# A change to a kernel

A Trainium2 kernel in Tile. Each change is traced through the code before it is run; then its result is given, and at the end why.

## The inputs

From the reference program:

~~~python
D_MODEL = 2048
BATCH = 1
SEQ = 256
DEPTH = 2
CHUNK = 64
Q_BLOCK = 128
CONV_DIM = D_MODEL
CONV_WIDTH = 31
N_HEADS = 16
QK_NOPE = 128
QK_ROPE = 64
QK_HEAD = QK_NOPE + QK_ROPE
V_HEAD = 128
MLA_DIM = N_HEADS * V_HEAD
Q_LORA = 512
KV_LORA = 512
ROPE_THETA = 10000.0
EPS = 1e-6
IN_SIZES = (CONV_DIM, CONV_DIM, CONV_DIM, Q_LORA, KV_LORA, QK_ROPE, MLA_DIM, D_MODEL, D_MODEL)
IN_DIM = 3 * CONV_DIM + Q_LORA + KV_LORA + QK_ROPE + MLA_DIM + 2 * D_MODEL
kernel_name = "hybrid_conformer_mla_gated_merge"
_drawn_inputs = setup_inputs
def setup_inputs(seed: int = 0) -> dict:
    key = jax.random.key(seed)
    ks = jax.random.split(key, 24)
    f32 = jnp.float32
    def nrm(k, shape, scale):
        return jax.random.normal(k, shape, f32) * scale
    def gain(k, shape):
        return 1.0 + 0.02 * jax.random.normal(k, shape, f32)
    x = jax.random.normal(ks[0], (BATCH, SEQ, D_MODEL), f32)
    offsets = jax.random.randint(ks[1], (BATCH, 1), 0, 1024, dtype=jnp.int32)
    positions = offsets + jnp.arange(SEQ, dtype=jnp.int32)[None, :]
    return {
        "x": x,
        "positions": positions,
        "norm_g": gain(ks[2], (DEPTH, D_MODEL)),
        "w_in": nrm(ks[3], (DEPTH, D_MODEL, IN_DIM), D_MODEL ** -0.5),
        "conv_w": nrm(ks[4], (DEPTH, CONV_WIDTH, CONV_DIM), CONV_WIDTH ** -0.5),
        "conv_b": nrm(ks[5], (DEPTH, CONV_DIM), 0.02),
        "conv_ln_g": gain(ks[6], (DEPTH, CONV_DIM)),
        "conv_ln_b": nrm(ks[7], (DEPTH, CONV_DIM), 0.02),
        "q_a_g": gain(ks[8], (DEPTH, Q_LORA)),
        "w_uq": nrm(ks[9], (DEPTH, Q_LORA, N_HEADS * QK_HEAD), Q_LORA ** -0.5),
        "kv_a_g": gain(ks[10], (DEPTH, KV_LORA)),
        "w_ukv": nrm(ks[11], (DEPTH, KV_LORA, N_HEADS * (QK_NOPE + V_HEAD)), KV_LORA ** -0.5),
        "q_norm_g": gain(ks[12], (DEPTH, QK_HEAD)),
        "k_norm_g": gain(ks[13], (DEPTH, QK_HEAD)),
        "w_proj_conv": nrm(ks[14], (DEPTH, CONV_DIM, D_MODEL), CONV_DIM ** -0.5),
        "w_proj_mla": nrm(ks[15], (DEPTH, MLA_DIM, D_MODEL), MLA_DIM ** -0.5),
        "w_out": nrm(ks[16], (DEPTH, D_MODEL, D_MODEL), D_MODEL ** -0.5),
    }
def setup_inputs(seed=0):
    import zlib
    import numpy as np
    out = dict(_drawn_inputs(seed))
    spreads = {}
    factors = {'norm_g': 6.338,
     'conv_b': 4.653,
     'conv_ln_g': 8.0,
     'conv_ln_b': 8.0,
     'q_a_g': 8.0,
     'kv_a_g': 8.0,
     'q_norm_g': 8.0,
     'k_norm_g': 8.0}
    for name, (base, spread) in spreads.items():
        noise = np.random.default_rng([zlib.crc32(name.encode()), seed]).standard_normal(out[name].shape)
        drawn = base * np.exp(spread * noise) if base else spread * noise
        out[name] = __import__('jax').numpy.asarray(drawn.astype(out[name].dtype))
    for name, factor in factors.items():
        out[name] = (out[name] * factor).astype(out[name].dtype)
    return out
~~~

## The kernel

This version passes the check below. Parts that the changes do not touch are left out, as marked.

~~~python
from collections import deque
from contextlib import ExitStack
import numpy as np
import concourse.bass as bass
import concourse.tile as tile
from concourse import mybir
from concourse._compat import with_exitstack
from concourse.masks import make_identity
F32 = mybir.dt.float32
F32R = mybir.dt.float32r
I32 = mybir.dt.int32
AF = mybir.ActivationFunctionType
ALU = mybir.AluOpType
AX = mybir.AxisListType
PSUM = bass.MemoryType.PSUM
P = 128
T = 2
SEQ = 256
D = 2048
NCT = D // P
DEPTH = 2
CONV_W = 31
PAD = CONV_W - 1
N_HEADS = 16
NOPE = 128
ROPE = 64
HALF = ROPE // 2
QK = NOPE + ROPE
# ... lines 29 to 36 stand in the diff
O_A, O_GLU, O_CGATE = 0, D, 2 * D
O_DOWN = 3 * D
O_MGATE = O_DOWN + DOWN
# ... lines 40 to 50 stand in the diff
    pi = Fraction(
        "3.14159265358979323846264338327950288419716939937510582097494459230781640628620899"
    )
    rest, out = 1 / (2 * pi), []
    for i in range(REVOLUTION_PIECES):
        unit = Fraction(1, 1 << (12 * (i + 1)))
        n = int(rest / unit)
        out.append(float(n * unit))
        rest -= n * unit
    return out
def blocks_of_layer():
    s = {"win": [], "wuq": [], "wukv": [], "wpc": [], "wpm": [], "wo": []}
    for _, n in DOWN_BLOCKS:
        s["win"].append(n)
    s["win"] += [512] * 24
    s["wuq"] = [2 * QK] * NPAIR
    s["wukv"] = [2 * (NOPE + VH)] * NPAIR
    for w in ("wpc", "wpm", "wo"):
# ... lines 69 to 75 stand in the diff
    layer_c = pool("layer_c", 1)
    raw_p = pool("raw", 3)
    split_p = pool("split", 3)
    big = pool("big", 6)
    uv_p = pool("uv", 9)
    work = pool("work", 1)
    work2 = pool("work2", 2)
    wide_p = pool("wide", 4)
    small = pool("small", 2)
    dram = pool("dram", 1, space=bass.MemoryType.DRAM)
    acc_p = pool("acc", 4, space=PSUM)
    tp_p = pool("tp", 2, space=PSUM)
    s_p = pool("s", 1, space=PSUM)
    x1_dram = dram.tile([T, P, D], F32, name="x1_dram")
    streams = {"win": (win, 16), "wuq": (wuq, 4), "wukv": (wukv, 4), "wpc": (wpc, 16), "wpm": (wpm, 16), "wo": (wo, 16)}
    taken = {}
    pieces, splits = [], []
    def plan(layer, stream):
        ap, nk = streams[stream]
        i, at = taken.get((layer, stream), (0, 0))
        n = blocks_of_layer()[stream][i]
        mine = []
        for g in range(nk // KG):
            size = P * KG * n
            pieces.append((ap[layer, at : at + size].rearrange("(p k c) -> p k c", p=P, k=KG), n))
            at += size
            for h in range(KG // KS):
                splits.append((len(pieces) - 1, h, n))
# ... lines 104 to 118 stand in the diff
            return
        piece, h, n = splits[i]
        load(piece)
        r = loaded[piece][:, h * KS : (h + 1) * KS, :]
        hi = split_p.tile([P, KS, n], F32R, tag="hi", name=f"hi{i}")
        lo = split_p.tile([P, KS, n], F32R, tag="lo", name=f"lo{i}")
        with tc.high_priority(offset=SPLIT_SOONER):
            nc.scalar.copy(hi, r)
            nc.vector.tensor_sub(lo, r, hi.bitcast(F32))
        done[i] = hi, lo
        for a in range(1, LOAD_AHEAD + 1):
            load(piece + a)
    attn, fill = deque(), deque()
    budget = {"fill": 0.0, "rate": 0.0}
    def background():
        if attn:
            attn.popleft()()
        budget["fill"] = min(budget["fill"] + budget["rate"], 4.0)
# ... lines 137 to 146 stand in the diff
            (f[1] if isinstance(f, tuple) else f)()
    def product(planned, stat, evacuate):
        nk, n, mine = planned
        pts = [acc_p.tile([P, 512], F32, tag="acc", name=f"acc{mine[0]}_{t}") for t in range(T)]
        for j, i in enumerate(mine):
            for a in range(SPLIT_AHEAD + 1):
                split(i + a)
            hi, lo = done[i]
            for t in range(T):
                for kk in range(KS):
                    k = j * KS + kk
                    sh, sl = stat(k, t)
                    first, last = k == 0, k == nk - 1
                    nc.tensor.matmul(pts[t][:, :n], sh, hi[:, kk, :], start=first, stop=False)
                    nc.tensor.matmul(pts[t][:, :n], sh, lo[:, kk, :], start=False, stop=False)
                    nc.tensor.matmul(pts[t][:, :n], sl, hi[:, kk, :], start=False, stop=last)
# ... lines 163 to 167 left out
    def stat_of(hi, lo):
        return lambda k, t: (hi[:, k, t * P : (t + 1) * P], lo[:, k, t * P : (t + 1) * P])
    def rsqrt(y, ms):
        shape = list(ms.shape)
        t = (wide_p if shape[-1] > 8 else work).tile(shape, F32, tag="w" if shape[-1] > 8 else f"rsq{shape[-1]}", name="rsq_t")
        yi, ti = y.bitcast(I32), t.bitcast(I32)
        nc.vector.tensor_scalar(ti, ms.bitcast(I32), 1, None, op0=ALU.logical_shift_right)
        nc.vector.tensor_scalar(yi, ti, -1.0, RSQRT_SEED, op0=ALU.mult, op1=ALU.add)
        for _ in range(3):
            nc.vector.tensor_mul(t, y, y)
            nc.vector.scalar_tensor_tensor(t, t, -0.5, ms, op0=ALU.mult, op1=ALU.mult)
            nc.vector.scalar_tensor_tensor(y, t, 1.5, y, op0=ALU.add, op1=ALU.mult)
    def rms_factor(out_ap, sums, n):
        ms = small.tile(list(sums.shape), F32, tag=f"ms{sums.shape[-1]}", name="ms")
        nc.vector.tensor_scalar(ms, sums, 1.0 / n, EPS, op0=ALU.mult, op1=ALU.add)
        rsqrt(out_ap, ms)
    ident = const.tile([P, P], F32, name="ident")
# ... lines 185 to 198 stand in the diff
        n = T * HALF
        invf_t = const.tile([P, HALF], F32, name="invf_t")
        nc.gpsimd.dma_start(invf_t, invf.partition_broadcast(P))
        pos_t = const.tile([P, T], I32, name="pos_t")
        nc.gpsimd.dma_start(pos_t, pos)
        posf = const.tile([P, T], F32, name="posf")
        nc.vector.tensor_copy(posf, pos_t)
        ang = const.tile([P, T, HALF], F32, name="ang")
        for t in range(T):
            nc.vector.tensor_scalar(ang[:, t, :], invf_t, posf[:, t : t + 1], None, op0=ALU.mult)
        ah = const.tile([P, T, HALF], F32R, name="ang_hi")
        nc.vector.tensor_copy(ah, ang)
        al = const.tile([P, T, HALF], F32, name="ang_lo")
        nc.vector.tensor_sub(al, ang, ah.bitcast(F32))
        turn = const.tile([P, T, HALF], F32, name="turn")
        whole = const.tile([P, T, HALF], F32, name="whole")
        frac = const.tile([P, T, HALF], F32, name="frac")
        big_half = 1.5 * 2.0**23
        def reduce_to(dst, src, scale):
            nc.vector.tensor_scalar(whole, src, scale, big_half, op0=ALU.mult, op1=ALU.add)
            nc.vector.tensor_scalar(whole, whole, -big_half, None, op0=ALU.add)
            nc.vector.scalar_tensor_tensor(dst, src, scale, whole, op0=ALU.mult, op1=ALU.subtract)
        first = True
        for piece in revolution_pieces():
            for a in (ah.bitcast(F32), al):
                reduce_to(turn if first else frac, a, piece)
                if not first:
                    nc.vector.tensor_add(turn, turn, frac)
                first = False
        for dst, shift in ((sin2, 0.0), (cos2, 0.25)):
            nc.vector.tensor_scalar(frac, turn, shift, None, op0=ALU.add)
            reduce_to(ang, frac, 1.0)
            for h in range(2):
                nc.scalar.activation(dst[:, :, h, :], ang, AF.Sin, scale=2.0 * np.pi)
    rinv_x = const.tile([P, T], F32, name="rinv_x")
    ss_x = const.tile([P, T, 4], F32, name="ss_x")
    def sum_x():
        tot = small.tile([P, T], F32, tag="totx", name="totx")
        nc.vector.reduce_sum(tot, ss_x, axis=AX.X)
# ... lines 238 to 247 stand in the diff
        )
    def first_sums():
# ... lines 250 to 256 stand in the diff
    for l in range(DEPTH):
# ... lines 258 to 282 stand in the diff
        def down_after(down=down, qkc=qkc, ss_d=ss_d, r_d=r_d, kpe=kpe, ccq=ccq, ssq_t=ssq_t, gqk=gqk, row=row, C=C):
            for t in range(T):
                for i, (a, n) in enumerate(((0, LORA), (LORA, LORA), (2 * LORA, ROPE))):
                    junk = work.tile([P, 512], F32, tag="junk", name="junk")
                    nc.scalar.activation(junk[:, :n], down[:, t, a : a + n], AF.Square, accum_out=ss_d[:, i, t : t + 1])
            rms_factor(r_d.rearrange("p a t -> p (a t)"), ss_d[:, 0:2, :].rearrange("p a t -> p (a t)"), LORA)
            for i in range(2):
                for t in range(T):
                    d = down[:, t, i * LORA : (i + 1) * LORA]
                    nc.vector.scalar_tensor_tensor(
                        d, d, r_d[:, i, t : t + 1], row[:, i * LORA : (i + 1) * LORA], op0=ALU.mult, op1=ALU.mult
                    )
            for c in range(0, 8, 2):
                tp = tp_p.tile([P, 2, SEQ], F32, tag="tp", name="tp_d")
                for j in range(2):
                    for t in range(T):
                        nc.tensor.transpose(
                            tp[:, j, t * P : (t + 1) * P], down[:, t, (c + j) * P : (c + j + 1) * P], ident
                        )
                nc.scalar.copy(qkc[:, 0, c : c + 2, :], tp)
                nc.vector.tensor_sub(qkc[:, 1, c : c + 2, :], tp, qkc[:, 0, c : c + 2, :].bitcast(F32))
            def gained(dst, table, base):
                g = row[:, base : base + ROPE].unsqueeze(1).broadcast_to([P, T, ROPE])
                nc.vector.tensor_mul(dst, table.rearrange("p t h d -> p t (h d)"), g)
            gained(ccq, cos2, R_KR)
            gained(ssq_t, sin2, R_KR)
            ka = work.tile([P, T, ROPE], F32, tag="qa", name="ka")
            kb = work.tile([P, T, ROPE], F32, tag="qb", name="kb")
            kp = down[:, :, 2 * LORA :]
            nc.vector.tensor_mul(ka, kp, ccq)
            nc.vector.tensor_mul(kb, kp, ssq_t)
            nc.vector.tensor_sub(kpe[:, :, :HALF], ka[:, :, :HALF], kb[:, :, HALF:])
# ... lines 315 to 329 stand in the diff
            [pv[:, 1536 + i * 512 : 2048 + i * 512].rearrange("p (t h d) -> p t h d", t=T, h=2) for i in (2 * j, 2 * j + 1)]
            for j in range(2)
        ]
        o_sb = big.tile([P, N_HEADS, SEQ], F32, tag="big", name=f"o_sb{l}")
        rinv = layer_c.tile([P, T, N_HEADS], F32, tag="rinv", name="rinv")
        pairs = {}
        def pair_of(b, pairs=pairs, v_split=v_split):
# ... lines 337 to 343 stand in the diff
                )
            return pairs[b]
        def uq_evac(b, t, ps, pair_of=pair_of):
            p = pair_of(b)
            nc.scalar.copy(p["q"][:, t].rearrange("p h d -> p (h d)"), ps)
            for h in range(2):
                junk = work.tile([P, 512], F32, tag="junk", name="junk")
                nc.scalar.activation(
                    junk[:, :QK], ps[:, h * QK : (h + 1) * QK], AF.Square, accum_out=p["ss"][:, 0, t, h : h + 1]
                )
        def ukv_evac(b, t, ps, pair_of=pair_of):
            p = pair_of(b)
# ... lines 356 to 366 stand in the diff
                ss, q, k = p["ss"], p["q"], p["k"]
                nc.vector.tensor_add(ss[:, 1], ss[:, 1], ss_d[:, 2, :].unsqueeze(2).broadcast_to([P, T, 2]))
                r = small.tile([P, 2, T, 2], F32, tag="r_p", name="r_p")
                flat = lambda a: a.rearrange("p a t h -> p (a t h)")
                rms_factor(flat(r), flat(ss), QK)
                rs = small.tile([P, T, 2], F32, tag="rs_p", name="rs_p")
# ... lines 373 to 422 stand in the diff
                nc.vector.tensor_mul(nb, nb, st["rs"])
                pr = work.tile([P, 2 * P + 2 * SEQ], F32, tag="pr", name="pr")
                sums = small.tile([P, T, 2], F32, tag="sums", name="sums")
                at = 0
                st["pr"] = []
                for t, s, nkeys in ((0, s0, P), (1, s1, SEQ)):
                    for h in range(2):
                        dst = pr[:, at : at + nkeys]
                        nc.scalar.activation(
                            dst, s[:, h, :], AF.Exp,
                            bias=nb[:, t, h : h + 1], scale=st["rs"][:, t, h : h + 1],
                            accum_out=sums[:, t, h : h + 1],
                        )
                        st["pr"].append(dst)
                        at += nkeys
                nc.vector.reciprocal(rinv[:, :, 2 * b : 2 * b + 2], sums)
            def turn_p():
                pr = st["pr"]
                tp0 = tp_p.tile([P, 2, SEQ], F32, tag="tp", name="tp_p0")
                tp1 = tp_p.tile([P, 2, P], F32, tag="tp", name="tp_p1")
                for h in range(2):
                    nc.tensor.transpose(tp0[:, h, :P], pr[h], ident)
                for h in range(2):
                    nc.tensor.transpose(tp0[:, h, P:], pr[2 + h][:, :P], ident)
                for h in range(2):
                    nc.tensor.transpose(tp1[:, h, :], pr[2 + h][:, P:], ident)
                for dst, src in ((slice(0, SEQ), tp0), (slice(SEQ, SEQ + P), tp1)):
                    nc.scalar.copy(pt_h[:, :, dst], src)
                    nc.vector.tensor_sub(pt_l[:, :, dst], src, pt_h[:, :, dst].bitcast(F32))
            def values():
                o_ps = tp_p.tile([P, 2, SEQ], F32, tag="tp", name="o_ps")
                pt, v = (pt_h, pt_l), (p["vh"], p["vl"])
                for h in range(2):
                    todo = [(0, 0, 0), (1, 0, 0), (1, 1, 0), (1, 0, 1), (0, 1, 0), (0, 0, 1)]
                    for n, (kt, i, j) in enumerate(todo):
                        queries = slice(0, SEQ) if kt == 0 else slice(SEQ, SEQ + P)
                        nc.tensor.matmul(
                            o_ps[:, h, kt * P :], v[j][:, kt, h, :], pt[i][:, h, queries],
                            start=n == 0, stop=n == len(todo) - 1,
                        )
# ... lines 463 to 471 stand in the diff
        glu_tp = {}
        def glu_evac(b, t, ps, us=us, glu_tp=glu_tp):
            r = rinv_x[:, t : t + 1]
            su = wide_p.tile([P, 2, 256], F32, tag="w", name="su")
            sg, u = su[:, 0], su[:, 1]
            nc.scalar.activation(sg, ps[:, 256:], AF.Sigmoid, scale=r)
            nc.vector.scalar_tensor_tensor(u, ps[:, :256], r, sg, op0=ALU.mult, op1=ALU.mult)
            if t == 0:
                glu_tp[b] = tp_p.tile([P, 2, SEQ], F32, tag="tp", name="tp_u")
            for j in range(2):
                nc.tensor.transpose(glu_tp[b][:, j, t * P : (t + 1) * P], u[:, j * P : (j + 1) * P], ident)
            if t == T - 1:
                ut = uv_p.tile([P, 2, PAD + SEQ], F32, tag="uv", name="u_t")
                nc.gpsimd.memset(ut[:, :, :PAD], 0.0)
                nc.scalar.copy(ut[:, :, PAD:], glu_tp.pop(b))
                us[b] = ut
        def conv(b, us=us, vs=vs, s1=s1, C=C):
            def tap(k):
                if k == 0:
                    vs[b] = uv_p.tile([P, 2, PAD + SEQ], F32, tag="uv", name="v_t")
                u, v = us[b], vs[b]
                for j in range(2):
                    ct = 2 * b + j
# ... lines 495 to 505 stand in the diff
                            nc.vector.tensor_copy(s1, v[:, j, :SEQ])
                        else:
                            nc.vector.tensor_add(s1, s1, v[:, j, :SEQ])
                    us.pop(b)
# ... lines 510 to 517 stand in the diff
                mu = tp_p.tile([P, SEQ], F32, tag="tp", name="mu")
                nc.tensor.matmul(mu, ones, s1, start=True, stop=True)
                nc.vector.tensor_copy(mu_sb, mu)
            def centre(b):
                v = vs[b][:, :, :SEQ]
                nc.vector.tensor_sub(v, v, wide(mu_sb))
                if b == 0:
                    nc.scalar.activation(s2, v, AF.Square)
                else:
                    sq = wide_p.tile([P, 2, SEQ], F32, tag="w", name="sq")
                    nc.scalar.activation(sq, v, AF.Square)
                    nc.vector.tensor_add(s2, s2, sq)
            def var():
                ps = tp_p.tile([P, SEQ], F32, tag="tp", name="var")
                for j in range(2):
                    nc.tensor.matmul(ps, ones, s2[:, j, :], start=j == 0, stop=j == 1)
                nc.vector.tensor_scalar(ms, ps, EPS, None, op0=ALU.add)
                rsqrt(rstd, ms)
            def apply(b):
                v = vs[b][:, :, :SEQ]
                nc.vector.tensor_mul(v, v, wide(rstd))
                for j in range(2):
                    ct = 2 * b + j
                    nc.scalar.activation(
                        v[:, j, :], v[:, j, :], AF.Silu,
                        bias=C[:, C_LB + ct : C_LB + ct + 1], scale=C[:, C_LG + ct : C_LG + ct + 1],
                    )
            fill.append((0.8, mean))
            for b in range(8):
                fill.append((1.2, lambda b=b: centre(b)))
            fill.append((4.5, var))
            for b in range(8):
                fill.append((0.7, lambda b=b: apply(b)))
        keep = {}
        def four(evac_src, dst_hi, dst_lo, c, t):
            tp = tp_p.tile([P, 4, P], F32, tag="tp", name="tp4")
            for j in range(4):
                nc.tensor.transpose(tp[:, j, :], evac_src[:, j * P : (j + 1) * P], ident)
            sl = (slice(None), slice(4 * c, 4 * c + 4), slice(t * P, (t + 1) * P))
            nc.scalar.copy(dst_hi[sl], tp)
            nc.vector.tensor_sub(dst_lo[sl], tp, dst_hi[sl].bitcast(F32))
        def mgate_evac(c, t, ps, keep=keep, o_sb=o_sb, rinv=rinv):
            if c == 0 and t == 0:
                keep["o"] = [big.tile([P, NCT, SEQ], F32R, tag="big", name=f"oT{i}") for i in range(2)]
            g = wide_p.tile([P, 4, P], F32, tag="w", name="gate")
            heads = slice(4 * c, 4 * c + 4)
            nc.scalar.activation(g, ps.rearrange("p (h d) -> p h d", h=4), AF.Silu, scale=rinv_x[:, t : t + 1])
            nc.vector.tensor_mul(g, g, rinv[:, t, heads].unsqueeze(2).broadcast_to([P, 4, P]))
            tp = tp_p.tile([P, 4, P], F32, tag="tp", name="tp_mg")
            for j in range(4):
                nc.tensor.transpose(tp[:, j, :], g[:, j, :], ident)
            z = o_sb[:, heads, t * P : (t + 1) * P]
            nc.vector.tensor_mul(z, tp, z)
            if t == T - 1:
                hi, lo = (a[:, heads, :] for a in keep["o"])
                nc.scalar.copy(hi, o_sb[:, heads, :])
                nc.vector.tensor_sub(lo, o_sb[:, heads, :], hi.bitcast(F32))
        def gmla_evac(c, t, ps, keep=keep):
            if c == 0 and t == 0:
                keep["ym"] = big.tile([P, T, D], F32, tag="big", name="ym")
            nc.scalar.activation(keep["ym"][:, t, c * 512 : (c + 1) * 512], ps, AF.Sigmoid, scale=rinv_x[:, t : t + 1])
# ... lines 579 to 581 left out
        def gconv_evac(c, t, ps, keep=keep):
            if c == 0 and t == 0:
                keep["sc"] = big.tile([P, T, D], F32, tag="big", name="sc")
            nc.scalar.activation(keep["sc"][:, t, c * 512 : (c + 1) * 512], ps, AF.Sigmoid, scale=rinv_x[:, t : t + 1])
        def cgate_evac(c, t, ps, keep=keep, vs=vs):
            if c == 0 and t == 0:
                keep["yc"] = [big.tile([P, NCT, SEQ], F32R, tag="big", name=f"ycT{i}") for i in range(2)]
            g = wide_p.tile([P, 512], F32, tag="w", name="gate")
            nc.scalar.activation(g, ps, AF.Silu, scale=rinv_x[:, t : t + 1])
            tp = tp_p.tile([P, 4, P], F32, tag="tp", name="tp_cg")
            for j in range(4):
                nc.tensor.transpose(tp[:, j, :], g[:, j * P : (j + 1) * P], ident)
            for i in range(2):
                v = vs[2 * c + i][:, :, t * P : (t + 1) * P]
                nc.vector.tensor_mul(v, tp[:, 2 * i : 2 * i + 2, :], v)
            if t == T - 1:
                hi, lo = keep["yc"]
                for b in (2 * c, 2 * c + 1):
                    v = vs[b][:, :, :SEQ]
                    nc.scalar.copy(hi[:, 2 * b : 2 * b + 2, :], v)
                    nc.vector.tensor_sub(lo[:, 2 * b : 2 * b + 2, :], v, hi[:, 2 * b : 2 * b + 2, :].bitcast(F32))
        def pconv_evac(c, t, ps, keep=keep):
            if c == 0 and t == 0:
                keep["y"] = [big.tile([P, NCT, SEQ], F32R, tag="big", name=f"yT{i}") for i in range(2)]
            blk = slice(c * 512, (c + 1) * 512)
            g = wide_p.tile([P, 512], F32, tag="w", name="gate")
# ... lines 608 to 610 left out
        def wout_evac(c, t, ps, keep=keep, l=l, last_layer=last_layer):
            blk = slice(c * 512, (c + 1) * 512)
            xt = wide_p.tile([P, 512], F32, tag="w", name="xres")
            nc.gpsimd.dma_start(xt, (x if l == 0 else x1_dram)[t, :, blk])
            nc.vector.tensor_add(xt, ps, xt)
            if last_layer:
                nc.sync.dma_start(out[t, :, blk], xt)
                return
            nc.gpsimd.dma_start(x1_dram[t, :, blk], xt)
            if c == 0 and t == 0:
                keep["h"] = [big.tile([P, NCT, SEQ], F32R, tag="big", name=f"hT{i}") for i in range(2)]
            junk = work.tile([P, 512], F32, tag="junk", name="junk")
            nc.scalar.activation(junk, xt, AF.Square, accum_out=ss_x[:, t, c : c + 1])
            tp = tp_p.tile([P, 4, P], F32, tag="tp", name="tp_h")
            for j in range(4):
                nc.tensor.transpose(tp[:, j, :], xt[:, j * P : (j + 1) * P], ident)
# ... lines 627 to 633 stand in the diff
                    lo[:, ct, t * P : (t + 1) * P], tp[:, j, :], g, a.bitcast(F32), op0=ALU.mult, op1=ALU.subtract
                )
        for kind, i, pl in planned:
            if kind == "down":
                if l == 0 and i == 0:
                    first_sums()
                elif i == 0:
                    sum_x()
                product(pl, stat_of(h_hi, h_lo), lambda t, ps, i=i: down_evac(i, t, ps))
                if l == 0 and i == 0:
                    rope_tables()
                if i == len(DOWN_BLOCKS) - 1:
                    down_after()
            elif kind == "glu":
# ... lines 648 to 650 left out
            elif kind == "uq":
                product(pl, lambda k, t: (qkc[:, 0, k, t * P : (t + 1) * P], qkc[:, 1, k, t * P : (t + 1) * P]),
                        lambda t, ps, i=i: uq_evac(i, t, ps))
            elif kind == "ukv":
                product(pl, lambda k, t: (qkc[:, 0, 4 + k, t * P : (t + 1) * P], qkc[:, 1, 4 + k, t * P : (t + 1) * P]),
                        lambda t, ps, i=i: ukv_evac(i, t, ps))
                attention(i)
                if i == NPAIR - 1:
                    layernorm()
            elif kind == "mgate":
                budget["rate"] = 1.2
                if i == 3:
                    drain(attn)
                product(pl, stat_of(h_hi, h_lo), lambda t, ps, i=i: mgate_evac(i, t, ps))
            elif kind == "gmla":
                product(pl, stat_of(h_hi, h_lo), lambda t, ps, i=i: gmla_evac(i, t, ps))
            elif kind == "pmla":
                product(pl, stat_of(*keep["o"]), lambda t, ps, i=i: pmla_evac(i, t, ps))
            elif kind == "gconv":
                product(pl, stat_of(h_hi, h_lo), lambda t, ps, i=i: gconv_evac(i, t, ps))
            elif kind == "cgate":
# ... lines 672 to 674 left out
            elif kind == "pconv":
# ... lines 676 to 680 left out
def _blocked(w, widths):
    k, at, out = w.shape[0] // (KG * P), 0, []
    for n in widths:
        b = w[:, at : at + n].reshape(k, KG, P, n).transpose(0, 2, 1, 3)
        out.append(b.reshape(-1))
        at += n
    return np.concatenate(out)
def _columns():
    cols = [np.arange(O_DOWN, O_DOWN + DOWN)]
    for b in range(8):
        cols += [np.arange(O_A + 256 * b, O_A + 256 * (b + 1)), np.arange(O_GLU + 256 * b, O_GLU + 256 * (b + 1))]
    for o in (O_MGATE, O_GMLA, O_GCONV, O_CGATE):
        cols.append(np.arange(o, o + D))
    return np.concatenate(cols)
def _layout(inp):
    f = lambda n: np.asarray(inp[n])
    bl = blocks_of_layer()
    cols = _columns()
    x = f("x").reshape(SEQ, D)
    pc = lambda v: v.reshape(NCT, P).T
# ... lines 701 to 725 stand in the diff
        "wukv": both("w_ukv", "wukv"),
        "wpc": both("w_proj_conv", "wpc"),
        "wpm": both("w_proj_mla", "wpm"),
# ... lines 729 to 735 stand in the diff
    import concourse.bacc as _bacc
    from concourse.bass_utils import run_bass_kernel_spmd as _run
    nc = _bacc.Bacc("TRN2", target_bir_lowering=False, num_devices=1)
    arrays, args = {}, []
    for name, a in _layout(inputs).items():
        a = np.ascontiguousarray(a)
        arrays[f"in_{name}"] = a
        args.append(nc.dram_tensor(f"in_{name}", a.shape, mybir.dt.from_np(a.dtype), kind="ExternalInput").ap())
    args.append(nc.dram_tensor("out_0", (T, P, D), F32, kind="ExternalOutput").ap())
    with tile.TileContext(nc, schedule_with_timeline_sim=True) as tc:
        trunk(tc, *args)
    r = _run(nc, [arrays], core_ids=[0])
    return r.results[0]["out_0"].reshape(1, SEQ, D)
~~~

## The check

Each version is built for the chip and then run in the instruction-level simulator with its race detector on. The run must end, and the outputs must be finite and agree with the reference within bounds. A version can fail by a data race, a semaphore race, a deadlock, NaN or inf, wrong values, a read of memory that it has not written, or a refusal by the build. The simulator fills memory that was never written with NaN and refuses most reads of bytes that still belong to an earlier tile. Tile gives a tile its slot at its first write; tiles of one tag take their slots in the order in which the code first writes them, while other ready work may be reordered; a deadlock over slots is found when the kernel is built.

## Change 1, to the kernel above

~~~diff
--- before.py
+++ after.py
@@ -29,8 +29,8 @@
 VH = 128
 LORA = 512
 DOWN = 2 * LORA + ROPE
-HALF_QK = QK // 2
 NPAIR = N_HEADS // 2
+CHUNK = 64
 EPS = 1e-6
 MASKED = -3.0e38
 RSQRT_SEED = float(0x5F3759DF)
@@ -40,11 +40,12 @@
 O_GCONV = O_MGATE + D
 O_GMLA = O_GCONV + D
 DOWN_BLOCKS = ((0, 384), (384, 384), (768, 320))
-C_G, C_CB, C_LG, C_LB, C_QG, C_KG, C_CW = 0, 16, 32, 48, 64, 66, 68
+C_CB, C_LG, C_LB, C_QG, C_KG, C_CW = 0, 16, 32, 48, 49, 50
 C_N = C_CW + NCT * CONV_W
 R_QA, R_KVA, R_QR, R_KR, R_N = 0, LORA, 2 * LORA, 2 * LORA + ROPE, 2 * LORA + 2 * ROPE
 KG = 4
 KS = 2
+N_WARM = 30
 REVOLUTION_PIECES = 6
 def revolution_pieces():
     from fractions import Fraction
@@ -69,7 +70,7 @@
         s[w] = [512] * 4
     return s
 @with_exitstack
-def trunk(ctx: ExitStack, tc: tile.TileContext, xT, x, pos, win, wuq, wukv, wpc, wpm, wo, cst, rows, masks, invf, out):
+def trunk(ctx: ExitStack, tc: tile.TileContext, xT, x, g_in, pos, win, wuq, wukv, wpc, wpm, wo, cst, rows, invf, out):
     nc = tc.nc
     pool = lambda name, bufs, **kw: ctx.enter_context(tc.tile_pool(name=name, bufs=bufs, **kw))
     const = pool("const", 1)
@@ -104,15 +105,29 @@
                 mine.append(len(splits) - 1)
         taken[layer, stream] = (i + 1, at)
         return nk, n, mine
+    plans = []
+    for l in range(DEPTH):
+        order = [("down", i, "win") for i in range(len(DOWN_BLOCKS))] + [("glu", 0, "win")]
+        for b in range(NPAIR):
+            order += [("uq", b, "wuq"), ("ukv", b, "wukv")]
+            if b + 1 < 8:
+                order.append(("glu", b + 1, "win"))
+        for kind, s in (("mgate", "win"), ("gmla", "win"), ("pmla", "wpm"), ("gconv", "win"), ("cgate", "win"), ("pconv", "wpc"), ("wout", "wo")):
+            order += [(kind, i, s) for i in range(4)]
+        plans.append([(k, i, plan(l, s)) for k, i, s in order])
     loaded, done = {}, {}
     LOAD_AHEAD, SPLIT_AHEAD = 2, 2
-    SPLIT_SOONER, FILL_LATER = 100, 500
+    SPLIT_SOONER = 100
     def load(i):
         if i >= len(pieces) or i in loaded:
             return
         ap, n = pieces[i]
         t = raw_p.tile([P, KG, n], F32, tag="raw", name=f"raw{i}")
-        nc.sync.dma_start(t, ap)
+        step = KS if i == 0 else KG
+        for k in range(0, KG, step):
+            if i == 0:
+                load_x(k // step)
+            nc.sync.dma_start(t[:, k : k + step, :], ap[:, k : k + step, :])
         loaded[i] = t
     def split(i):
         if i >= len(splits) or i in done:
@@ -137,10 +152,7 @@
         while fill and budget["fill"] > 0:
             cost, f = fill.popleft()
             budget["fill"] -= cost
-            before = tc.cur_priority
-            tc.cur_priority = before + FILL_LATER
             f()
-            tc.cur_priority = before
     def drain(q):
         while q:
             f = q.popleft()
@@ -185,14 +197,18 @@
     make_identity(nc, ident)
     ones = const.tile([P, P], F32, name="ones")
     nc.vector.memset(ones, 1.0 / D)
-    consts = []
-    for l in range(DEPTH):
-        c = const.tile([P, C_N], F32, name=f"cst{l}")
-        nc.gpsimd.dma_start(c, cst[l])
-        consts.append(c)
+    ones_r = const.tile([P, P], F32R, name="ones_r")
+    nc.scalar.copy(ones_r, ones)
+    warm = tp_p.tile([P, P], F32, tag="tp", name="warm")
+    for i in range(N_WARM):
+        nc.tensor.matmul(warm, ones_r, ones_r, start=i == 0, stop=i == N_WARM - 1)
+    gains = const.tile([P, DEPTH, NCT], F32, name="gains")
+    nc.sync.dma_start(gains, g_in)
     x_in = big.tile([P, NCT, SEQ], F32, tag="big", name="x_in")
-    for g in range(4):
-        nc.scalar.dma_start(x_in[:, 4 * g : 4 * g + 4, :], xT[:, 4 * g : 4 * g + 4, :])
+    x_chunks = [(0, 2), (2, 4), (4, 8), (8, 12), (12, 16)]
+    def load_x(i):
+        a, b = x_chunks[i]
+        nc.sync.dma_start(x_in[:, a:b, :], xT[:, a:b, :])
     cos2 = const.tile([P, T, 2, HALF], F32, name="cos2")
     sin2 = const.tile([P, T, 2, HALF], F32, name="sin2")
     def rope_tables():
@@ -238,10 +254,17 @@
         rms_factor(rinv_x, tot, D)
     h_hi = big.tile([P, NCT, SEQ], F32R, tag="big", name="h_hi")
     h_lo = big.tile([P, NCT, SEQ], F32R, tag="big", name="h_lo")
-    for a in range(3):
-        load(a)
+    load(0)
+    for i in range(2, len(x_chunks)):
+        load_x(i)
+        if i < len(x_chunks) - 1:
+            load(i - 1)
+    consts = []
+    for l in range(DEPTH):
+        c = const.tile([P, C_N], F32, name=f"cst{l}")
+        consts.append(c)
     for c in range(NCT):
-        g = consts[0][:, C_G + c : C_G + c + 1]
+        g = gains[:, 0, c : c + 1]
         nc.scalar.activation(h_hi[:, c, :], x_in[:, c, :], AF.Copy, scale=g)
         nc.vector.scalar_tensor_tensor(
             h_lo[:, c, :], x_in[:, c, :], g, h_hi[:, c, :].bitcast(F32), op0=ALU.mult, op1=ALU.subtract
@@ -250,7 +273,7 @@
         for t in range(T):
             for c in range(4):
                 xt = wide_p.tile([P, 512], F32, tag="w", name="xres")
-                nc.gpsimd.dma_start(xt, x[t, :, c * 512 : (c + 1) * 512])
+                nc.sync.dma_start(xt, x[t, :, c * 512 : (c + 1) * 512])
                 junk = work.tile([P, 512], F32, tag="junk", name="junk")
                 nc.scalar.activation(junk, xt, AF.Square, accum_out=ss_x[:, t, c : c + 1])
         sum_x()
@@ -258,25 +281,19 @@
         last_layer = l == DEPTH - 1
         C = consts[l]
         col = lambda base, i=0, C=C: C[:, base + i : base + i + 1]
-        order = [("down", i, "win") for i in range(len(DOWN_BLOCKS))] + [("glu", 0, "win")]
-        for b in range(NPAIR):
-            order += [("uq", b, "wuq"), ("ukv", b, "wukv")]
-            if b + 1 < 8:
-                order.append(("glu", b + 1, "win"))
-        for kind, s in (("mgate", "win"), ("gmla", "win"), ("pmla", "wpm"), ("gconv", "win"), ("cgate", "win"), ("pconv", "wpc"), ("wout", "wo")):
-            order += [(kind, i, s) for i in range(4)]
-        planned = [(k, i, plan(l, s)) for k, i, s in order]
+        planned = plans[l]
         down_row = big.tile([P, T * DOWN + R_N], F32, tag="big", name=f"down{l}")
         down = down_row[:, : T * DOWN].rearrange("p (t n) -> p t n", t=T)
         row = down_row[:, T * DOWN :]
-        nc.gpsimd.dma_start(row, rows[l].partition_broadcast(P))
+        nc.sync.dma_start(row, rows[l].partition_broadcast(P))
+        nc.sync.dma_start(C, cst[l])
         qkc = big.tile([P, 2, 8, SEQ], F32R, tag="big", name=f"qkc{l}")
         ss_d = small.tile([P, 3, T], F32, tag="ss_d", name="ss_d")
         r_d = small.tile([P, 2, T], F32, tag="r_d", name="r_d")
         kpe = layer_c.tile([P, T, ROPE], F32, tag="kpe", name="kpe")
         ccq = layer_c.tile([P, T, ROPE], F32, tag="ccq", name="ccq")
         ssq_t = layer_c.tile([P, T, ROPE], F32, tag="ssq_t", name="ssq_t")
-        gqk = layer_c.tile([P, 2], F32, tag="gqk", name="gqk")
+        gqk = layer_c.tile([P, 1], F32, tag="gqk", name="gqk")
         def down_evac(i, t, ps, down=down):
             at, n = DOWN_BLOCKS[i]
             nc.scalar.activation(down[:, t, at : at + n], ps, AF.Copy, scale=rinv_x[:, t : t + 1])
@@ -315,15 +332,11 @@
             nc.vector.tensor_add(kpe[:, :, HALF:], kb[:, :, :HALF], ka[:, :, HALF:])
             gained(ccq, cos2, R_QR)
             gained(ssq_t, sin2, R_QR)
-            nc.vector.tensor_mul(gqk, C[:, C_QG : C_QG + 2], C[:, C_KG : C_KG + 2])
-        qk_t = big.tile([P, 4, 2, 2, SEQ], F32R, tag="big", name=f"qk_t{l}")
-        msk = wide_p.tile([P, 2, SEQ], F32, tag="w", name="msk")
-        nc.gpsimd.dma_start(msk[HALF_QK : HALF_QK + 2], masks)
-        for i in (0, 2):
-            for h in range(2):
-                nc.gpsimd.tensor_copy(
-                    qk_t[HALF_QK : HALF_QK + 2, i, 1, h, :], msk[HALF_QK : HALF_QK + 2, i // 2, :]
-                )
+            nc.vector.tensor_mul(gqk, C[:, C_QG : C_QG + 1], C[:, C_KG : C_KG + 1])
+        qk_t = big.tile([P, 13 * SEQ], F32R, tag="big", name=f"qk_t{l}")
+        nope_t = qk_t[:, : 8 * SEQ].rearrange("p (i h s) -> p i h s", i=4, h=2)
+        rope_t = qk_t[:, 8 * SEQ : 12 * SEQ].rearrange("p (i h s) -> p i h s", i=2, h=2)
+        rope_l = qk_t[:, 12 * SEQ :]
         pv = big.tile([P, 3584], F32R, tag="big", name=f"pv{l}")
         pt_h, pt_l = (pv[:, i * 768 : (i + 1) * 768].rearrange("p (h q) -> p h q", h=2) for i in range(2))
         v_split = [
@@ -337,7 +350,8 @@
             if b not in pairs:
                 pairs[b] = dict(
                     q=work2.tile([P, T, 2, QK], F32, tag="q", name="q"),
-                    k=work2.tile([P, T, 2, QK], F32, tag="k", name="k"),
+                    k=work2.tile([P, T, 2, NOPE], F32, tag="k", name="k"),
+                    r=work2.tile([P, 2, T, 2, ROPE], F32, tag="r", name="r"),
                     vh=v_split[b % 2][0],
                     vl=v_split[b % 2][1],
                     ss=small.tile([P, 2, T, 2], F32, tag="ss_p", name="ss_p"),
@@ -356,11 +370,11 @@
             v = ps.rearrange("p (h a d) -> p h a d", h=2, a=2)
             nc.scalar.copy(p["vh"][:, t], v[:, :, 1, :])
             nc.vector.tensor_sub(p["vl"][:, t], v[:, :, 1, :], p["vh"][:, t].bitcast(F32))
-            nc.scalar.copy(p["k"][:, t, :, :NOPE], v[:, :, 0, :])
+            nc.scalar.copy(p["k"][:, t], v[:, :, 0, :])
             for h in range(2):
                 junk = work.tile([P, 512], F32, tag="junk", name="junk")
                 nc.scalar.activation(junk[:, :NOPE], v[:, h, 0, :], AF.Square, accum_out=p["ss"][:, 1, t, h : h + 1])
-        def attention(b, pair_of=pair_of, ss_d=ss_d, kpe=kpe, ccq=ccq, ssq_t=ssq_t, gqk=gqk, qk_t=qk_t, o_sb=o_sb, pt_h=pt_h, pt_l=pt_l, rinv=rinv):
+        def attention(b, pair_of=pair_of, ss_d=ss_d, kpe=kpe, ccq=ccq, ssq_t=ssq_t, gqk=gqk, nope_t=nope_t, rope_t=rope_t, rope_l=rope_l, o_sb=o_sb, pt_h=pt_h, pt_l=pt_l, rinv=rinv):
             p = pair_of(b)
             st = {}
             def stats():
@@ -373,50 +387,62 @@
                 nc.vector.tensor_scalar(rs, r[:, 0], float(QK**-0.5), None, op0=ALU.mult)
                 st["rs"] = rs
                 rk = r[:, 1].unsqueeze(3)
-                nc.vector.tensor_mul(k[:, :, :, :NOPE], k[:, :, :, :NOPE], rk.broadcast_to([P, T, 2, NOPE]))
+                nc.vector.tensor_mul(k, k, rk.broadcast_to([P, T, 2, NOPE]))
                 nc.vector.tensor_mul(
-                    k[:, :, :, NOPE:], kpe.unsqueeze(2).broadcast_to([P, T, 2, ROPE]), rk.broadcast_to([P, T, 2, ROPE])
+                    p["r"][:, 1], kpe.unsqueeze(2).broadcast_to([P, T, 2, ROPE]), rk.broadcast_to([P, T, 2, ROPE])
                 )
                 qr = q[:, :, :, NOPE:]
                 qa = work.tile([P, T, 2, ROPE], F32, tag="qa", name="qa")
                 qb = work.tile([P, T, 2, ROPE], F32, tag="qb", name="qb")
                 nc.vector.tensor_mul(qa, qr, ccq.unsqueeze(2).broadcast_to([P, T, 2, ROPE]))
                 nc.vector.tensor_mul(qb, qr, ssq_t.unsqueeze(2).broadcast_to([P, T, 2, ROPE]))
+                qr = p["r"][:, 0]
                 nc.vector.tensor_sub(qr[:, :, :, :HALF], qa[:, :, :, :HALF], qb[:, :, :, HALF:])
                 nc.vector.tensor_add(qr[:, :, :, HALF:], qb[:, :, :, :HALF], qa[:, :, :, HALF:])
-            def turn(which, part):
+            halves = (slice(0, ROPE), slice(ROPE, 2 * ROPE))
+            def turn_nope(which):
                 src = p["qk"[which]]
-                lo_d, hi_d = part * HALF_QK, (part + 1) * HALF_QK
                 tp = tp_p.tile([P, 2, SEQ], F32, tag="tp", name="tp_qk")
                 for h in range(2):
                     for t in range(T):
-                        nc.tensor.transpose(tp[:HALF_QK, h, t * P : (t + 1) * P], src[:, t, h, lo_d:hi_d], ident)
-                hi, lo = qk_t[:HALF_QK, 2 * which, part], qk_t[:HALF_QK, 2 * which + 1, part]
-                s = tp[:HALF_QK]
+                        nc.tensor.transpose(tp[:, h, t * P : (t + 1) * P], src[:, t, h, :NOPE], ident)
+                hi, lo = nope_t[:, 2 * which], nope_t[:, 2 * which + 1]
                 if which == 0:
-                    g = gqk[:HALF_QK, part : part + 1]
-                    nc.scalar.activation(hi, s, AF.Copy, scale=g)
-                    nc.vector.scalar_tensor_tensor(lo, s, g, hi.bitcast(F32), op0=ALU.mult, op1=ALU.subtract)
+                    nc.scalar.activation(hi, tp, AF.Copy, scale=gqk)
+                    nc.vector.scalar_tensor_tensor(lo, tp, gqk, hi.bitcast(F32), op0=ALU.mult, op1=ALU.subtract)
                 else:
-                    nc.scalar.copy(hi, s)
-                    nc.vector.tensor_sub(lo, s, hi.bitcast(F32))
+                    nc.scalar.copy(hi, tp)
+                    nc.vector.tensor_sub(lo, tp, hi.bitcast(F32))
+            def turn_rope(which):
+                src = p["r"][:, which]
+                tp = tp_p.tile([P, SEQ], F32, tag="tp", name="tp_rope")
+                for t in range(T):
+                    nc.tensor.transpose(tp[:, t * P : (t + 1) * P], src[:, t].rearrange("p h d -> p (h d)"), ident)
+                for h in range(2):
+                    own, other = halves[h], halves[1 - h]
+                    nc.scalar.copy(rope_t[own, which, h, :], tp[own])
+                    if which == 0:
+                        nc.vector.tensor_sub(rope_t[other, 0, h, :], tp[own], rope_t[own, 0, h, :].bitcast(F32))
+                    else:
+                        nc.scalar.copy(rope_t[other, 1, h, :], tp[own])
+                        nc.vector.tensor_sub(rope_l[own], tp[own], rope_t[own, 1, h, :].bitcast(F32))
             def scores():
                 s0 = s_p.tile([P, 2, P], F32, tag="s0", name="s0")
                 s1 = s_p.tile([P, 2, SEQ], F32, tag="s1", name="s1")
                 for t, s, nkeys in ((0, s0, P), (1, s1, SEQ)):
+                    qs, ks = slice(t * P, (t + 1) * P), slice(0, nkeys)
                     for h in range(2):
-                        n = 0
-                        for part in range(2):
-                            for qi, ki in ((0, 2), (1, 2), (0, 3)):
-                                rows_n = HALF_QK + (2 if part == 1 and (qi, ki) == (0, 2) else 0)
-                                nc.tensor.matmul(
-                                    s[:, h, :],
-                                    qk_t[:rows_n, qi, part, h, t * P : (t + 1) * P],
-                                    qk_t[:rows_n, ki, part, h, :nkeys],
-                                    start=n == 0,
-                                    stop=n == 5,
-                                )
-                                n += 1
+                        own = halves[h]
+                        terms = [
+                            (rope_t[:, 0, h, qs], rope_t[:, 1, h, ks]),
+                            (nope_t[:, 0, h, qs], nope_t[:, 2, h, ks]),
+                            (nope_t[:, 0, h, qs], nope_t[:, 3, h, ks]),
+                            (nope_t[:, 1, h, qs], nope_t[:, 2, h, ks]),
+                            (rope_t[own, 0, h, qs], rope_l[own, ks]),
+                        ]
+                        for n, (qa, ka) in enumerate(terms):
+                            nc.tensor.matmul(s[:, h, :], qa, ka, start=n == 0, stop=n == len(terms) - 1)
+                    nc.vector.memset(s[:CHUNK, :, nkeys - CHUNK :], MASKED)
                 nb = small.tile([P, T, 2], F32, tag="nb", name="nb")
                 nc.vector.tensor_reduce(nb[:, 0], s0, axis=AX.X, op=ALU.max, negate=True)
                 nc.vector.tensor_reduce(nb[:, 1], s1, axis=AX.X, op=ALU.max, negate=True)
@@ -463,9 +489,9 @@
                 nc.scalar.copy(o_sb[:, 2 * b : 2 * b + 2, :], o_ps)
                 pairs.pop(b)
             attn.append(stats)
-            for which in range(2):
-                for part in range(2):
-                    attn.append(lambda which=which, part=part: turn(which, part))
+            for turn in (turn_rope, turn_nope):
+                for which in range(2):
+                    attn.append(lambda turn=turn, which=which: turn(which))
             attn.extend((scores, turn_p, values))
         us, vs = {}, {}
         s1 = layer_c.tile([P, SEQ], F32, tag="s1c", name="s1c")
@@ -495,11 +521,12 @@
                     w = C[:, C_CW + ct * CONV_W + k : C_CW + ct * CONV_W + k + 1]
                     dst, src = v[:, j, :SEQ], u[:, j, k : k + SEQ]
                     if k == 0:
-                        nc.vector.tensor_scalar(
+                        i = nc.vector.tensor_scalar(
                             dst, src, w, C[:, C_CB + ct : C_CB + ct + 1], op0=ALU.mult, op1=ALU.add
                         )
                     else:
-                        nc.vector.scalar_tensor_tensor(dst, src, w, dst, op0=ALU.mult, op1=ALU.add)
+                        i = nc.vector.scalar_tensor_tensor(dst, src, w, dst, op0=ALU.mult, op1=ALU.add)
+                    tc.keep_in_program_order(i)
                 if k == CONV_W - 1:
                     for j in range(2):
                         if b == 0 and j == 0:
@@ -510,8 +537,8 @@
             for k in range(CONV_W):
                 fill.append((0.7, lambda k=k: tap(k)))
         def layernorm(vs=vs, s1=s1, C=C):
-            s2 = work2.tile([P, 2, SEQ], F32, tag="q", name="s2")
-            stats = work2.tile([P, 3, SEQ], F32, tag="k", name="ln_stats")
+            s2 = work2.tile([P, 2, SEQ], F32, tag="k", name="s2")
+            stats = work2.tile([P, 3, SEQ], F32, tag="q", name="ln_stats")
             mu_sb, ms, rstd = (stats[:, i] for i in range(3))
             wide = lambda a: a.unsqueeze(1).broadcast_to([P, 2, SEQ])
             def mean():
@@ -627,7 +654,7 @@
             hi, lo = keep["h"]
             for j in range(4):
                 ct = 4 * c + j
-                g = consts[l + 1][:, C_G + ct : C_G + ct + 1]
+                g = gains[:, l + 1, ct : ct + 1]
                 a = hi[:, ct, t * P : (t + 1) * P]
                 nc.scalar.activation(a, tp[:, j, :], AF.Copy, scale=g)
                 nc.vector.scalar_tensor_tensor(
@@ -701,25 +728,18 @@
     cst = np.zeros((DEPTH, P, C_N), np.float32)
     rows = np.zeros((DEPTH, R_N), np.float32)
     for l in range(DEPTH):
-        for at, n in ((C_G, "norm_g"), (C_CB, "conv_b"), (C_LG, "conv_ln_g"), (C_LB, "conv_ln_b")):
+        for at, n in ((C_CB, "conv_b"), (C_LG, "conv_ln_g"), (C_LB, "conv_ln_b")):
             cst[l, :, at : at + NCT] = pc(f(n)[l])
         for at, n in ((C_QG, "q_norm_g"), (C_KG, "k_norm_g")):
-            g = f(n)[l]
-            cst[l, :HALF_QK, at] = g[:HALF_QK]
-            cst[l, :HALF_QK, at + 1] = 1.0
-            cst[l, : NOPE - HALF_QK, at + 1] = g[HALF_QK:NOPE]
+            cst[l, :, at] = f(n)[l, :NOPE]
         cst[l, :, C_CW:] = f("conv_w")[l].reshape(CONV_W, NCT, P).transpose(2, 1, 0).reshape(P, -1)
         rows[l] = np.concatenate([f("q_a_g")[l], f("kv_a_g")[l], f("q_norm_g")[l, NOPE:], f("k_norm_g")[l, NOPE:]])
-    masks = np.zeros((2, 2, SEQ), np.float32)
-    masks[0, 0, :64] = 1.0
-    masks[0, 1, 64:128] = MASKED
-    masks[1, 0, 128:192] = 1.0
-    masks[1, 1, 192:] = MASKED
     invf = (10000.0 ** (-(np.arange(0, ROPE, 2).astype(np.float64) / ROPE))).astype(np.float32)
     both = lambda n, s: np.stack([_blocked(f(n)[l], bl[s]) for l in range(DEPTH)])
     return {
         "xT": np.ascontiguousarray(x.reshape(SEQ, NCT, P).transpose(2, 1, 0)),
         "x": x.reshape(T, P, D),
+        "g": np.ascontiguousarray(f("norm_g").reshape(DEPTH, NCT, P).transpose(2, 0, 1)),
         "pos": np.ascontiguousarray(f("positions").reshape(T, P).T),
         "win": np.stack([_blocked(f("w_in")[l][:, cols], bl["win"]) for l in range(DEPTH)]),
         "wuq": both("w_uq", "wuq"),
@@ -729,7 +749,6 @@
         "wo": both("w_out", "wo"),
         "cst": cst,
         "rows": rows,
-        "masks": masks,
         "invf": invf,
     }
 def kernel(**inputs):
~~~

### Trace

**Step 1. The hunks in order.**
1. Constants: `HALF_QK` out, `CHUNK = 64` in; `C_G` leaves `cst`; `N_WARM = 30`.
2. `trunk`: `g_in` added after `x`, `masks` removed.
3. `plans` for both layers built up front; `load(0)` is split in two DMAs and calls `load_x`.
4. The `FILL_LATER` priority shift is removed.
5. `ones_r` (F32R), 30 matmuls into `warm` (tag `tp`), `gains`, `x_chunks` on the sync queue.
6. Load order; the `cst` DMA moves into the layer; `xres`, `row` DMAs move to sync; `gqk` is [P,1].
7. `qk_t` becomes `nope_t`, `rope_t`, `rope_l`; mask rows are gone; `k` shrinks, new tag `r`.
8. `turn_nope`, `turn_rope`, five-term scores, a vector memset into PSUM `s0`/`s1`.
9. `keep_in_program_order` on conv taps; `s2`/`stats` swap tags; next layer's gain from `gains`.
10. Host: `g` added, `masks` removed, `cst` repacked.

**Step 2. Arguments and constants.** The dict order xT, x, g, pos, win, wuq, wukv, wpc, wpm, wo, cst, rows, invf matches the signature. `g` is (P, DEPTH, NCT), the shape of `gains`. Columns: CB 0–15, LG 16–31, LB 32–47, QG 48, KG 49, CW from 50. No overlap. `cst[l]` is read by `gqk`, conv and layernorm, all after `nc.sync.dma_start(C, cst[l])`. The one early reader, `consts[l + 1]`, now reads `gains`.

**Step 3. Loading x.** `load(0)`: k = 0, 2 gives `load_x(0)`, `load_x(1)`, chunks 0–2 and 2–4. The loop i = 2, 3, 4 loads 4–8, 8–12, 12–16 and calls `load(1)`, `load(2)`. All 16 tiles are written, and three raw tiles fill three slots. `load_x` is defined before `load(0)` is called.

**Step 4. Sync-queue cycle?** `row` and `cst` are emitted after raw0–2. `down_row` is the fourth `big` tile of 6 in layer 0, so it does not wait. `first_sums` issues eight `xres` loads into 4 slots. Each slot is freed by a ScalarE Square that needs only that load and the `junk` slot of the Square before it. With `plans` complete, lookahead at layer 0's last `wout` now loads and splits layer 1's pieces. `split(i+2)` needs the slot of split i−1, whose matmuls are already emitted. Layer 1's `row` DMA waits for a `big` slot held by layer 0 tiles (`ym`, `sc`, `yc`, `yT`), whose readers need only DMAs emitted earlier. No cycle follows from the printed lines.

**Step 5. `warm`.** It is written 30 times with `start=i == 0`, never read, and its slot is released after the last matmul. `ones_r` is written by `nc.scalar.copy` first. The output is 128 fp32 columns, inside one bank.

**Step 6. Who writes `rope_t` and `rope_l`.** The transpose input `src[:, t]` is [128, 2·64], so partitions 0–63 hold head 0 and 64–127 hold head 1.
- which = 0, h = 0: hi goes to partitions 0–63 of `rope_t[:,0,0]`, lo to 64–127. For h = 1 it is mirrored.
- which = 1: hi goes to both halves, lo to `rope_l[own]`; h = 0 and h = 1 together fill all 128 partitions.

Term 0 contracts 128 partitions: qh·kh + ql·kh. Term 4 is qh·kl on `own`. The nope terms are (0,2), (0,3), (1,2), which are hh, hl, lh. Size is 13·256·4 = 13312 B, below the earlier 16384 B. `p["r"][:, 0]` and `[:, 1]` are fully written in `stats`, which is queued before the turns.

**Step 7. Shifted partitions.** Is `tensor_sub(rope_t[other,...], tp[own], rope_t[own,...])` legal? The Trainium skill, VectorE: DVE Perf Modes, says the back end compares start partitions of SBUF inputs only. It also says the hang needs two SBUF inputs in different quadrants. Here one input is PSUM and both inputs start at `own`; only the output moves, by 64. The same page's model tracks output start quadrant separately from input start quadrant, which admits such a move. The ScalarE copy to `rope_t[other,1]` has one input and a 64-aligned output start.

**Step 8. Row tiles in one bank.** `s0` is [P,2,128] fp32, 1 KiB. `s1` is [P,2,256], 2 KiB. Each holds both heads in one bank. Term 4 has K = 64: for h = 0 on partitions 0–63 (row tile 0), for h = 1 on 64–127 (row tile 64). Both write the same bank on all four quadrants. The Trainium skill, PSUM — Partial Sum Buffer, warns that different row tiles of one tiling mode must not write one bank at once. Tile gives two TensorE instructions queue order only.

PE order for t = 0 is: h0 terms 0–3 (K = 128), h0 term 4 (rows 0–63), h1 terms 0–3 (K = 128), h1 term 4 (rows 64–127). The two half-height matmuls are never neighbours: four full-height matmuls, which use every row group, stand between them. The skill's TensorE page states that matmuls start and end in program order. After h1 term 4 of `s0` comes a matmul into `s1`, another bank. The neighbours of term 4 overlap it in rows and are of another tiling mode, so the cited collision case is not met. The order of `terms` is what keeps the two apart.

**Step 9. Written bits.** h1's `start=True` clears the bits of the whole bank after h0's group has ended, so h0's data stays. Term 4 adds where terms 0–3 set the bits. The next pair's first matmul has `start=True` and overwrites the masked bytes.

**Step 10. The mask.** For t = 0, nkeys = 128: queries 0–63 lose keys 64–127. For t = 1: queries 128–191 lose keys 192–255. The old rows did the same: q 0–63 with k 64–127, and q 128–191 with k 192–255. The memset is a 4-byte VectorE write, ordered after the matmuls and before the reduce and Exp on the same tile. With `rs` = r·0.072, −3e38·rs overflows only if r exceeds about 15. With `q_a_g` near 8, q has rms near 8 and r is near 0.125, so the product stays finite and Exp gives 0.

**Step 11. Gains.** Nope dims are on partitions, and `gqk` = gq·gk is applied to q only. The rope gains come from `row`, as before.

**Step 12. Tags and space.** `q` is 3072 B and `stats` 3072 B. `k` is 2048 B and `s2` 2048 B. `r` adds 2 × 2048 B and `k` drops 2 × 1024 B. With `ones_r` (512 B) and `gains` (128 B), less 144 B from `cst`, growth is about 2.5 KiB. The total cannot be formed from the printed lines. `stats` and `s2` take the slots of pair 6, and pair 6's attention steps are popped earlier.

**Step 13. Conv order.** `keep_in_program_order` is called on VectorE taps that `fill` already emits first-in first-out. It adds only forward edges. The lines that set `budget` for `glu` are left out.

**Step 14. Weighing.** No certain fault was found. The riskiest new access is `rope_t[own, 0, h, qs]` against `rope_l[own, ks]` into a bank shared by both heads. It is closed by the `terms` list, which places four full-height matmuls between the half-height ones. Lesser risks are SBUF space, the partition-shifted writes and a slot cycle at build. The forecast is a pass.

Verdict before the run: it passes the check (chance of passing: 66 in 100).

### Result

The version failed with a data race.

~~~text
PsumBankConflict: PSUM bank conflict (core 0): PE WRITE(s0_1266) and the earlier PE WRITE(s0_1266) both use PSUM bank 6, partitions 0-31, and nothing orders them: the earlier instruction is PE instruction #604 and engine PE is only synchronized with PE instructions through #585. PSUM collision: two Tensor Engine matmuls from different row tiles (stationary operands at SBUF partitions 0 and 64, tiling mode 64x128) write the same PSUM bank quadrant (partitions 0-127 and 0-127) without ordering. The PE array runs different row tiles of one tiling mode concurrently; on trn2 this is NRT error 1004 (PSUM_COLLISION) at 4 or more fp32 columns per matmul and silently wrong sums at 1-2 columns.
Prior Instruction I-1272 :  PE Matmult out=[dt.float32@s0_1266_set:[[256, 128], [1, 128]]] in=[dt.float32r@qk_t0_202_set+3072:[[3328, 64], [1, 128]], dt.float32r@qk_t0_202_set+2048:[[3328, 64], [1, 128]]] start_tensor_calc=False stop_tensor_calc=True tile_size=(64, 128) tile_position=(0, 0) 
Current Instruction I-1277 :  PE Matmult out=[dt.float32@s0_1266_set+128:[[256, 128], [1, 128]]] in=[dt.float32r@qk_t0_202_set+216064:[[3328, 64], [1, 128]], dt.float32r@qk_t0_202_set+215296:[[3328, 64], [1, 128]]] start_tensor_calc=False stop_tensor_calc=True tile_size=(64, 128) tile_position=(64, 0)  update:S[PE_49]+=15
~~~

## Trying a fix

The message sets PE instruction I-1277 (stationary at partition 64, tile_position (64, 0)) against the earlier I-1272 (stationary at partition 0), both 64x128 tiles writing bank 6 of `s0`. They are the last term, `(rope_t[own, 0, h, qs], rope_l[own, ks])`, for h = 1 and h = 0. `own` gives partitions 0-63, then 64-127. The change set this off by giving the low key product a 64-row contraction. Step 8 saw both row tiles but took the four full-height matmuls between them for an order; the check counts none, as PE is synchronized only through #585, before #604. The same term writes `s1`. A repair has to keep both heads on one row tile. A 128-row term with zero key rows opposite `own` does so without an added wait.

~~~diff
--- before.py
+++ after.py
@@ -334,8 +334,8 @@
             gained(ssq_t, sin2, R_QR)
             nc.vector.tensor_mul(gqk, C[:, C_QG : C_QG + 1], C[:, C_KG : C_KG + 1])
-        qk_t = big.tile([P, 13 * SEQ], F32R, tag="big", name=f"qk_t{l}")
+        qk_t = big.tile([P, 14 * SEQ], F32R, tag="big", name=f"qk_t{l}")
         nope_t = qk_t[:, : 8 * SEQ].rearrange("p (i h s) -> p i h s", i=4, h=2)
         rope_t = qk_t[:, 8 * SEQ : 12 * SEQ].rearrange("p (i h s) -> p i h s", i=2, h=2)
-        rope_l = qk_t[:, 12 * SEQ :]
+        rope_l = qk_t[:, 12 * SEQ :].rearrange("p (h s) -> p h s", h=2)
         pv = big.tile([P, 3584], F32R, tag="big", name=f"pv{l}")
         pt_h, pt_l = (pv[:, i * 768 : (i + 1) * 768].rearrange("p (h q) -> p h q", h=2) for i in range(2))
@@ -426,5 +426,7 @@
                     else:
                         nc.scalar.copy(rope_t[other, 1, h, :], tp[own])
-                        nc.vector.tensor_sub(rope_l[own], tp[own], rope_t[own, 1, h, :].bitcast(F32))
+                        nc.vector.tensor_sub(rope_l[own, h, :], tp[own], rope_t[own, 1, h, :].bitcast(F32))
+                        if b == 0:
+                            nc.scalar.activation(rope_l[other, h, :], tp[own], AF.Copy, scale=0.0)
             def scores():
                 s0 = s_p.tile([P, 2, P], F32, tag="s0", name="s0")
@@ -433,5 +435,4 @@
                     qs, ks = slice(t * P, (t + 1) * P), slice(0, nkeys)
                     for h in range(2):
-                        own = halves[h]
                         terms = [
                             (rope_t[:, 0, h, qs], rope_t[:, 1, h, ks]),
@@ -439,5 +440,5 @@
                             (nope_t[:, 0, h, qs], nope_t[:, 3, h, ks]),
                             (nope_t[:, 1, h, qs], nope_t[:, 2, h, ks]),
-                            (rope_t[own, 0, h, qs], rope_l[own, ks]),
+                            (rope_t[:, 0, h, qs], rope_l[:, h, ks]),
                         ]
                         for n, (qa, ka) in enumerate(terms):
~~~

All five terms now contract 128 partitions, so no two row tiles meet in `s0` or `s1`. The added rows multiply the low query part by zeros, written at pair 0 of each layer and left alone afterwards. `qk_t` grows to 14336 B, still below the 16384 B of a `big` slot, so space is unchanged. The remaining risks are the constant-scale Copy into F32R and a fault that the early stop hid; both look small. Chance of passing: 86 in 100.

The patched version passed the check.

The patch passes, and the two row tiles are gone: a cure. It gives up the half-height last term, with one more plane and two zero writes per layer. It was not run on a chip. "A repair has to keep both heads on one row tile" is too strong: a wait on head 0's last matmul would also serve. The zeroing could stand beside the allocation of `qk_t`.

## Why change 1 failed

The rule comes from the message and from the PSUM page cited in step 8: writes from different row tiles of one tiling mode into one bank quadrant need synchronization from software, and queue order does not supply it. Before the change every score matmul began at partition 0. That page reports such collisions on trn2 as error 1004; whether these two overlap on a chip, four matmuls apart, was not run.

The trace in hindsight. Step 8 found the right pair, the shared bank and the rule, then closed it: "The order of `terms` is what keeps the two apart." It rested on the statement that matmuls start and end in program order. That order says a later matmul does not start or end before an earlier one. It does not say that the earlier has finished when a later one starts. So the step's conclusion from the neighbours of term 4, that "the cited collision case is not met", does not follow: the pair that matters need not be neighbours. The step also assumed that four full-height matmuls act as a barrier, an order that the check does not accept.

Step 8 had itself noted that two TensorE instructions get queue order only. In `scores`, all operands are written by the turns beforehand, and no line between head 0's last term and head 1's last term waits on the former.

Step 14 repeats the error with "It is closed by the `terms` list". The patched version keeps that order of terms and makes the last one full height; the failed run already had that order, and the check did not accept it as keeping the two row tiles apart.

Step 2 also miscounts: `consts[l + 1]` was not "the one early reader". The loop that fills `h_hi` read `consts[0]` before any layer began. The diff moves that read to `gains` too, so nothing fails by it.

To carry over. When a change adds matmuls whose operands start at different partitions with fewer than 128 rows, check whether two of them, of one tiling mode, write one PSUM bank quadrant. Separate banks or quadrants, a wait on the first one's completion, or full height with zeros in the unused rows close it; other matmuls standing between them in the queue do not satisfy the checker.
